# A change to a kernel

A Trainium2 kernel in raw Bass. Each change is traced through the code before it is run; then its result is given, and at the end why.

## The inputs

From the reference program:

~~~python
D_MODEL = 1024
BATCH = 1
SEQ = 1024
DEPTH = 1
PLE_DIM = 256
MIX_WIDTH = D_MODEL
POOL_WIDTH = MIX_WIDTH // 2
POOL_WINDOWS = (2, 4, 8, 16)
N_POOL_GROUPS = len(POOL_WINDOWS)
POOL_GROUP = POOL_WIDTH // N_POOL_GROUPS
HEAD_DIM = 64
ATTN_WIDTH = MIX_WIDTH - POOL_WIDTH
N_Q_HEADS = ATTN_WIDTH // HEAD_DIM
N_KV_HEADS = 2
GQA_GROUP = N_Q_HEADS // N_KV_HEADS
KV_WIDTH = N_KV_HEADS * HEAD_DIM
IN_WIDTH = POOL_WIDTH + ATTN_WIDTH + 2 * KV_WIDTH
WINDOW = 128
BLOCK = 128
D_FF = 4 * D_MODEL
LN_EPS = 1e-5
DEEPNORM_ALPHA = (2 * DEPTH) ** 0.25
DEEPNORM_BETA = (8 * DEPTH) ** -0.25
NEG_INF = -1e30
CHUNK = 64
N_PREV_CHUNKS = 8
BAND = (N_PREV_CHUNKS + 1) * CHUNK
H_A = 8
H_B = 8
W_A = H_A * HEAD_DIM
W_B = H_B * HEAD_DIM
W_MIX = W_A + W_B
W_IN = 3 * W_MIX
REL_CLIP = 128
SB_BLOCK = 128
D_FF_2 = 2816
CONV_WIDTH = 3
N_MOD = 6
EPS = 1e-6
_drawn_inputs = setup_inputs
def setup_inputs(seed=0):
    out = dict(first_inputs(seed))
    for name, value in second_inputs(seed + 1).items():
        if name != "x":
            out[name + "_2"] = value
    return out
def setup_inputs(seed=0):
    import zlib
    import numpy as np
    out = dict(_drawn_inputs(seed))
    spreads = {}
    factors = {'attn_sinks': 8.0, 'ln1_b': 2.676, 'b_ple_gate': 8.0, 'conv_b_2': 5.569}
    for name, (base, spread) in spreads.items():
        noise = np.random.default_rng([zlib.crc32(name.encode()), seed]).standard_normal(out[name].shape)
        drawn = base * np.exp(spread * noise) if base else spread * noise
        out[name] = __import__('jax').numpy.asarray(drawn.astype(out[name].dtype))
    for name, factor in factors.items():
        out[name] = (out[name] * factor).astype(out[name].dtype)
    return out
~~~

## The kernel

This version passes the check below. Parts that the changes do not touch are left out, as marked.

~~~python
import concourse.bass as bass
from concourse import mybir
from contextlib import ExitStack
F32 = mybir.dt.float32
F32R = mybir.dt.float32r
I32 = mybir.dt.int32
ALU = mybir.AluOpType
ACT = mybir.ActivationFunctionType
ds = bass.ds
P = 128
D = 1024
S = 1024
KT = D // P
RT = S // P
HB = 512
# ... lines 16 to 18 left out
QSCALE = 0.125
DFF = 4096
DFF2 = 2816
W1 = 2
WA = 5
# ... lines 24 to 38 left out
        rows, at = [], list(loads)
# ... lines 40 to 45 left out
        per = [at[0] - loads[0], at[1] - loads[1]]
# ... lines 47 to 53 left out
SEG = stream_table()
class Chain:
    def __init__(self, eng, sem):
        self.eng, self.sem, self.base, self.n, self.at = eng, sem, 0, 0, None
    def enter(self, i, per):
        self.base += self.n
        self.at, self.per, self.n = i, per, 0
    def leave(self, times):
        assert self.n == self.per, (self.n, self.per)
        self.base, self.at, self.n = self.base + times * self.per, None, 0
    def link(self, ins):
        ins.then_inc(self.sem, 1)
        self.n += 1
        if self.at is None:
            self.eng.wait_ge(self.sem, self.base + self.n)
        else:
# ... lines 70 to 77 stand in the diff
    out = out[0]
    ctx = ExitStack()
    with ctx:
        ctx.enter_context(nc.allow_non_contiguous_dma("per-feature vectors go to partitions"))
        def sem(name):
            return ctx.enter_context(nc.semaphore(name))
# ... lines 84 to 88 left out
        def place(name, shape, dt, at):
            return nc.alloc_sbuf_tensor_at(name, shape, dt, offset=at)
        KB = 1024
        R_T = region(64 * KB)
        R_A = region(32 * KB)
        R_H = region(32 * KB)
        R_M = region(32 * KB)
        R_S = region(20 * KB)
        R_W = region(10 * KB)
        R_B = region(26 * KB)
# ... lines 99 to 103 left out
        actT_hi = place("actT_hi", [P, KT, S], F32R, R_T)
        actT_lo = place("actT_lo", [P, KT, S], F32R, R_T + 32 * KB)
        acc = place("acc", [P, RT, D], F32, R_A)
        ypool = place("ypool", [P, 4, S], F32, R_A)
        o1 = place("o1", [P, RT, HB], F32, R_A + 16 * KB)
        hid_hi = place("hid_hi", [P, 4, S], F32R, R_H)
        hid_lo = place("hid_lo", [P, 4, S], F32R, R_H + 16 * KB)
        rows2 = place("rows2", [P, RT, D], F32, R_H)
# ... lines 112 to 124 stand in the diff
        evac = place("evac", [P, 2, S], F32, R_B)
        row_a = place("row_a", [P, D], F32, R_B + 8 * KB)
# ... lines 127 to 140 left out
        prob1 = place("prob1", [P, 2, 2 * P], F32, R_B + 8 * KB)
        pT1_hi = place("pT1_hi", [P, 2, 2 * P], F32R, R_B + 10 * KB)
        pT1_lo = place("pT1_lo", [P, 2, 2 * P], F32R, R_B + 12 * KB)
        NA = WA * P
        prob2 = place("prob2", [P, 2, NA], F32, R_B)
        pT2_hi = place("pT2_hi", [P, 2, NA], F32R, R_B + 5 * KB)
        pT2_lo = place("pT2_lo", [P, 2, NA], F32R, R_B + 10 * KB)
        bias2 = place("bias2", [P, 2, NA], F32, R_B + 15 * KB)
        bias_up = place("bias_up", [P, 2, NA], F32, R_B + 20 * KB)
        logit = place("logit", [P, 3, HB], F32, R_B)
# ... lines 151 to 159 left out
        ident = small("ident", [P, P])
# ... lines 161 to 192 left out
        wcnt_i = small("wcnt_i", [P, 16], I32)
# ... lines 194 to 199 stand in the diff
        w_ready = sem("w_ready")
        tile_done = sem("tile_done")
        m_rows = sem("m_rows")
        t_free = sem("t_free")
        x_used = sem("x_used")
        m_free = sem("m_free")
# ... lines 206 to 211 stand in the diff
        setup = sem("setup")
# ... lines 213 to 220 left out
        v_done = sem("v_done")
        s_done = sem("s_done")
        nm_ready = sem("nm_ready")
        p_ready = sem("p_ready")
        pt_done = sem("pt_done")
        pt_hi_s = sem("pt_hi_s")
        pt_lo_s = sem("pt_lo_s")
        pv_done = sem("pv_done")
# ... lines 229 to 238 left out
        o_done = sem("o_done")
# ... lines 240 to 262 left out
        bias_rdy = sem("bias_rdy")
        b_s = sem("b_s")
        b_l = sem("b_l")
# ... lines 266 to 273 left out
        b_pv = sem("b_pv")
# ... lines 275 to 279 left out
        TILE = {n: SEG[n]["tile"] for n in SEG}
        CH = {n: SEG[n]["chunk"] for n in SEG}
        UN = {n: SEG[n]["unit"] for n in SEG}
# ... lines 283 to 287 left out
        BSTEPS = [(hh, hf, kt) for hh in range(2) for hf in range(2) for kt in range(4 * hf + 3, -1, -1)]
        NB = len(BSTEPS)
# ... lines 290 to 295 stand in the diff
            w_in_t = w_in.rearrange("(k p) n -> p k n", p=P)
# ... lines 297 to 299 left out
            in2_t = w_in2.rearrange("(k p) n -> p k n", p=P)
            up_t = w_up.rearrange("(k p) n -> p k n", p=P)
            def raw_k(slot, a, b):
                return raw[:, slot, a * P:b * P].rearrange("p (k n) -> p k n", n=P)
# ... lines 304 to 329 left out
            with sp.Fori(0, SEG["ff"]["n"]) as i:
                for c, (u, slot, _, _) in enumerate(SEG["ff"]["rows"]):
# ... lines 332 to 334 left out
                    else:
                        sp.dma_start(raw[:, slot, 0:D], w_ff2[ds((i * 4 + (c - 4)) * P, P), :]).then_inc(raw_in[slot], 16)
            with sp.Fori(0, SEG["gate"]["n"]) as i:
                for c, (u, slot, _, _) in enumerate(SEG["gate"]["rows"]):
# ... lines 339 to 350 stand in the diff
            def up_units(name, i, i0):
                nh = sum(r_[0] == "S" for r_ in SEG[name]["rows"]) // 2
                for c, (u, slot, _, _) in enumerate(SEG[name]["rows"]):
                    room(name, None if isinstance(i, int) else i, c)
                    if u == "S":
                        col = i * (4 * P) + ((c // 2) * P + (c % 2) * DFF2 + i0 * 4 * P)
# ... lines 357 to 364 left out
        def _(pool):
# ... lines 366 to 404 left out
            def split(name, i, c):
                seg = SEG[name]
                u, slot, load, t = seg["rows"][c]
                g, size = UN[name] + c, (10 * P if name == "gate" else 8 * P)
                at = 0 if i is None else i
                def val(per, base):
                    return base if i is None else at * per + base
                pool.wait_ge(raw_in[slot], val(seg["per"][slot], load))
                if u == "M":
# ... lines 414 to 428 stand in the diff
                src = raw[:, slot, 0:size]
                nk = size // P
                pool.tensor_tensor(hi.rearrange("p (k n) -> p k n", n=P), src.rearrange("p (k n) -> p k n", n=P),
                                   ones[:, :].unsqueeze(1).to_broadcast([P, nk, P]), ALU.mult).then_inc(split_hi, 1)
# ... lines 433 to 438 stand in the diff
                else:
                    with pool.Fori(0, SEG[name]["n"]) as i:
# ... lines 441 to 443 left out
        def _(pe):
            pe.wait_ge(consts, 1)
            def passes(out_ap, a_hi, a_lo, b_hi, b_lo, start, stop, check=False):
                pe.matmul(out_ap, a_hi, b_hi, start=start, stop=False, skip_group_check=check)
                pe.matmul(out_ap, a_hi, b_lo, start=False, stop=False, skip_group_check=check)
                return pe.matmul(out_ap, a_lo, b_hi, start=False, stop=stop, skip_group_check=check)
# ... lines 450 to 466 left out
            def tile(i, per_u, u, per_t, t, rows=None):
                pe.wait_ge(w_ready, i * per_u + (u + 1))
                if not isinstance(i, int) or t + per_t * i >= 2:
                    pe.wait_ge(t_free, i * per_t + (t - 1))
                if rows is not None:
                    pe.wait_ge(m_free, i * 8 + rows)
                tile_mm(t % 2).then_inc(tile_done, 1)
# ... lines 474 to 489 left out
            def pool_mix(g):
# ... lines 491 to 494 left out
                for half in range(2):
                    last = passes(pt[:, half, :], pwr_hi[:, g, :], pwr_lo[:, g, :],
# ... lines 497 to 531 stand in the diff
                        last = passes(pt[:, hh, qt * 64:(qt + 1) * 64], pT_hi[:, s % 2, j * P:(j + 1) * P],
                                      pT_lo[:, s % 2, j * P:(j + 1) * P], v_hi[:, kt, 64 * hh:64 * hh + 64],
# ... lines 534 to 542 stand in the diff
                outputs(15)
            pe.wait_ge(tp_lo, TPJ["x"] + 16)
            for t in range(6):
                tile(0, 0, t, 0, t)
                if t == 5:
# ... lines 548 to 561 stand in the diff
                    pe.wait_ge(w_ready, u + 4 * c + 4)
                    for r in range(RT):
# ... lines 564 to 628 left out
                gate_back(i, 1)
# ... lines 630 to 640 stand in the diff
                    if hh:
                        pe.wait_ge(bias_cp, i * 4 + (2 * pp + hh))
                    for c0 in range(0, NA, HB):
                        c1 = min(c0 + HB, NA)
# ... lines 645 to 660 stand in the diff
                    hh, hf, kt = BSTEPS[s]
# ... lines 662 to 669 stand in the diff
                    _, n, co = bcols(hf, kt)
# ... lines 671 to 674 left out
                    last = pe.matmul(o, tri[:, which, :], sp_lo[:, s % 2, 0:n], start=False, stop=True,
                                     skip_group_check=True)
                    if sm is not None:
                        last.then_inc(sm, 1)
# ... lines 679 to 684 stand in the diff
                        last = passes(pt[:, hh, qt * 64:(qt + 1) * 64], wt_hi[:, s % 2, j * P:(j + 1) * P],
                                      wt_lo[:, s % 2, j * P:(j + 1) * P], v_hi[:, kt, 64 * hh:64 * hh + 64],
                                      v_lo[:, kt, 64 * hh:64 * hh + 64], s % 12 == 0 and j == 0, False, True)
                    last.then_inc(b_pv, 1)
                scores(0)
# ... lines 690 to 695 stand in the diff
                            sums_of(s - 2, 1, None)
                    if 1 <= s <= NB:
                        at(b_sp, s)
# ... lines 699 to 712 stand in the diff
            pe.wait_ge(gb_rows, 2)
# ... lines 714 to 732 left out
        def _(act):
# ... lines 734 to 769 left out
            def tile_out(i, per, t, buf, func=ACT.Copy, **kw):
                act.wait_ge(tile_done, i * per + (t + 1))
                if not isinstance(i, int) or t + per * i >= 2:
                    act.wait_ge(x_used, i * per + (t - 1))
                act.activation(buf[:, t % 2, :], pd[:, t % 2, :], func, **kw).then_inc(t_free, 1)
# ... lines 775 to 777 left out
            for t in range(5):
                tile_out(0, 0, t, evac_att)
                if t:
                    act.wait_ge(pool_mm, t)
# ... lines 782 to 788 stand in the diff
                    act.activation(prob[:, s % 2, 0:n], prob[:, s % 2, 0:n], ACT.Exp, bias=nmx[:, s:s + 1],
                                   accum_out=den[:, s:s + 1]).then_inc(p_ready, 1)
                def parts(s):
                    n = (min(s % 8, W - 1) + 1) * P
# ... lines 793 to 813 stand in the diff
            for g in range(4):
                act.activation(actT_hi[:, g, :], ypool[:, g, :], ACT.Copy).then_inc(yp_hi, 1)
# ... lines 816 to 854 left out
            def row_squares(n0):
# ... lines 856 to 858 left out
                act.wait_ge(sq_done, n0 + RT)
                act.activation(rms[:, 0:8], ssq[:, 0:8], ACT.Sqrt, bias=eps[:, 1:2], scale=1.0 / D)\
                    .then_inc(ss_done, 1)
# ... lines 862 to 890 stand in the diff
                    if s < NB:
                        n = cols(s)
# ... lines 893 to 899 stand in the diff
                        act.activation(logit[:, (s - 2) % 3, 0:n], logit[:, (s - 2) % 3, 0:n], ACT.Exp)\
                            .then_inc(b_w, 1)
                    if s < NB:
                        n = cols(s)
                        at(b_t, s + 1)
                        act.activation(soft[:, s % 2, 0:n], soft[:, s % 2, 0:n], ACT.Exp).then_inc(b_exp, 1)
# ... lines 906 to 917 stand in the diff
# ... lines 918 to 959 left out
        def _(dve):
            ch = Chain(dve, vchain)
            link = ch.link
            def split(hi, lo, src, sem_):
                link(dve.tensor_copy(hi, src))
                dve.tensor_tensor(lo, src, hi.bitcast(F32), ALU.subtract).then_inc(sem_, 1)
# ... lines 966 to 990 left out
            for g in range(4):
# ... lines 992 to 1005 left out
                dve.sem_inc(x_used, 1)
                if g:
# ... lines 1008 to 1027 stand in the diff
                    if sinks is None:
                        dve.tensor_scalar(nmx[:, s:s + 1], mx[:, s:s + 1], -1.0, None, ALU.mult)\
                            .then_inc(nm_ready, 1)
                    else:
                        h = sinks + 4 * (s // 8)
                        dve.tensor_scalar(nmx[:, s:s + 1], mx[:, s:s + 1], sink[:, h:h + 1], -1.0,
                                          ALU.max, ALU.mult).then_inc(nm_ready, 1)
# ... lines 1035 to 1047 stand in the diff
                    link(dve.tensor_tensor(den[:, :], den[:, :], sden[:, :], ALU.add))
                link(dve.reciprocal(rinv[:, :], den[:, :]))
                for hh in range(2):
                    last = dve.tensor_tensor(o_out(hh), pt[:, hh, :].rearrange("p (r c) -> p r c", c=64),
# ... lines 1052 to 1062 stand in the diff
                    .then_inc(yp_lo, 1)
# ... lines 1064 to 1162 left out
            def scaled_rows(n, rd):
                dve.wait_ge(ss_done, n)
                link(dve.reciprocal(rinv[:, 0:8], rms[:, 0:8]))
                for r in range(RT):
                    last = dve.tensor_scalar(rows2[:, r, :], acc[:, r, :], rinv[:, r:r + 1], None, ALU.mult)
# ... lines 1168 to 1196 stand in the diff
                    return n, co, kt >= 4 * hf, 2 + (hh * 2 + hf) % 2
                for s in range(NB + 2):
                    if s >= 2:
                        n, co, onto, bank = geo(s - 2)
                        lg = logit[:, (s - 2) % 3, 0:n]
                        at(b_c, s - 1)
                        ins = dve.tensor_tensor(lg, lg, pt[:, bank, co:co + n], ALU.subtract)
                        if onto:
                            link(ins)
                            ins = dve.tensor_tensor(lg[:, 0:P], lg[:, 0:P], drop[:, :], ALU.add)
# ... lines 1207 to 1221 left out
                    if s >= 2:
                        z = s - 2
# ... lines 1224 to 1240 stand in the diff
                col = 16 + n if n < 8 else 40 + n - 8
# ... lines 1242 to 1251 left out
            def gated_row(r, row_gate, gt, mf, sem_wait):
                sem_wait()
                dve.wait_ge(m_free, mf)
# ... lines 1255 to 1260 stand in the diff
                    gated_row(r, row_a, gated1, 8 * ch_ + r, lambda: dve.wait_ge(m_rows, 8 * ch_ + r + 1))
# ... lines 1262 to 1266 left out
            def up_tiles(name, i, nh):
                for j in range(nh):
                    dve.wait_ge(x_used, i * 8 + (TILE[name] + 2 * j))
                    for v in range(2):
# ... lines 1271 to 1278 left out
                        ins = dve.scalar_tensor_tensor(out=y[:, 2:S], in0=u[:, 0:S - 2], scalar=cw[:, 0, ds(f, 1)],
# ... lines 1280 to 1330 left out
~~~

## The check

Each version is built for the chip and then run in the instruction-level simulator with its race detector on. The run must end, and the outputs must be finite and agree with the reference within bounds. A version can fail by a data race, a semaphore race, a deadlock, NaN or inf, wrong values, a read of memory that it has not written, or a refusal by the build. The simulator fills memory that was never written with NaN and refuses most reads of bytes that still belong to an earlier tile.

## Change 1, to the kernel above

~~~diff
--- before.py
+++ after.py
@@ -70,8 +70,7 @@
             self.eng.wait_ge(self.sem, self.at * self.per + (self.base + self.n))
 def build(nc, x, p, w_in, w_pool, pool_scale, attn_sinks, w_out, ln1_g, ln1_b, w_ff1, w_ff2,
           ln2_g, ln2_b, w_ple, w_ple_gate, b_ple_gate, c_2, w_ada_2, b_ada_2, w_in_2, rel_rev,
-          g_a_2, g_b_2, w_out_2, w_up_2, conv_w_2, conv_b_2, w_down_2, final_g_2, out,
-          stop=99):
+          g_a_2, g_b_2, w_out_2, w_up_2, conv_w_2, conv_b_2, w_down_2, final_g_2, out):
     x, p, w_in, w_pool, w_out = x[0], p[0, 0], w_in[0], w_pool[0], w_out[0]
     w_ff1, w_ff2, w_ple, w_ple_gate = w_ff1[0], w_ff2[0], w_ple[0], w_ple_gate[0]
     w_ada, w_in2, w_out2, w_up, w_down = w_ada_2[0], w_in_2[0], w_out_2[0], w_up_2[0], w_down_2[0]
@@ -112,13 +111,18 @@
         p_rows = place("p_rows", [P, RT, 256], F32, R_H + 8 * KB)
         mv_hi = place("mv_hi", [P, 4, D], F32R, R_M)
         mv_lo = place("mv_lo", [P, 4, D], F32R, R_M + 16 * KB)
-        q_hi = place("q_hi", [P, S], F32R, R_M)
-        q_lo = place("q_lo", [P, S], F32R, R_M + 4 * KB)
-        k_hi = place("k_hi", [P, S], F32R, R_M + 8 * KB)
-        k_lo = place("k_lo", [P, S], F32R, R_M + 12 * KB)
-        v_hi = place("v_hi", [P, RT, P], F32R, R_M + 16 * KB)
-        v_lo = place("v_lo", [P, RT, P], F32R, R_M + 20 * KB)
+        def qkv_set(name, q_at, kv_at):
+            return dict(
+                q=(place(f"q_hi{name}", [P, S], F32R, q_at), place(f"q_lo{name}", [P, S], F32R, q_at + 4 * KB)),
+                k=(place(f"k_hi{name}", [P, S], F32R, kv_at), place(f"k_lo{name}", [P, S], F32R, kv_at + 4 * KB)),
+                v=(place(f"v_hi{name}", [P, RT, P], F32R, kv_at + 8 * KB),
+                   place(f"v_lo{name}", [P, RT, P], F32R, kv_at + 12 * KB)))
+        att1 = [qkv_set("1a", R_M, R_H + 8 * KB)]
+        att1.append(dict(att1[0], q=(place("q_hi1b", [P, S], F32R, R_H + 24 * KB),
+                                     place("q_lo1b", [P, S], F32R, R_H + 28 * KB))))
+        att2 = [qkv_set("2a", R_M, R_M + 8 * KB), qkv_set("2b", R_A, R_A + 8 * KB)]
         evac_att = place("evac_att", [P, 2, S], F32, R_M + 24 * KB)
+        v_cols = place("v_cols", [P, S], F32, R_A + 24 * KB)
         st_hi = place("st_hi", [P, 2, 10, P], F32R, R_S)
         st_lo = place("st_lo", [P, 2, 10, P], F32R, R_S + 10 * KB)
         raw = place("raw", [P, 2, 10 * P], F32, R_W)
@@ -194,6 +198,8 @@
         assert top[0] <= nc.sbuf_usable_end, top[0]
         pd = ctx.enter_context(nc.psum_tensor("pd", [P, 2, 2 * HB], F32))
         pt = ctx.enter_context(nc.psum_tensor("pt", [P, 4, HB], F32))
+        x_mid = nc.dram_tensor("x_mid", [S, D], F32).ap()
+        ptT = pt[:, 2:4, :].rearrange("p a b -> p (a b)")
         ext = nc.dram_tensor("rel_ext", [8, 768], F32)
         raw_in = [sem("raw_in0"), sem("raw_in1")]
         split_hi = sem("split_hi")
@@ -206,6 +212,11 @@
         tp_done = sem("tp_done")
         tp_hi = sem("tp_hi")
         tp_lo = sem("tp_lo")
+        jb_done = sem("jb_done")
+        jb_hi = sem("jb_hi")
+        jb_lo = sem("jb_lo")
+        mid_out = sem("mid_out")
+        mid_in = sem("mid_in")
         x_in = sem("x_in")
         x_back = [sem(f"x_back{r}") for r in range(RT)]
         consts = sem("consts")
@@ -290,6 +301,25 @@
         def bcols(hf, kt):
             q0 = max(kt * P, hf * HB)
             return q0, (hf + 1) * HB - q0, q0 - hf * HB
+        JOBS1 = [("Q", 0), ("Q", 1)]
+        JOBS2 = [("V", 0), ("V", 1), ("Q", 0), ("Q", 1), ("K", 0), ("K", 1), ("T", 0), ("T", 1)]
+        NJ1, NJ2, NL2 = len(JOBS1), len(JOBS2), 6
+        def job_plan(jobs, before, steps, total):
+            work = [(e, kind, half, k) for e, (kind, half) in enumerate(jobs) if kind != "T" for k in range(KT)]
+            parts = [[] for _ in range(total)]
+            rest = work[before:]
+            for g, w in enumerate(rest):
+                parts[g * steps // len(rest)].append(w)
+            for e, (kind, half) in enumerate(jobs):
+                if kind == "T":
+                    parts[total - 2 + half].append((e, kind, half, KT - 1))
+            return work[:before], parts
+        PLAN1 = job_plan(JOBS1, 0, 14, 16)
+        PLAN_A = job_plan(JOBS2, KT, 14, 16)
+        PLAN_B = job_plan(JOBS2, 0, 21, NB)
+        PLAN_ALONE = job_plan(JOBS2, 0, 14, 16)
+        def ended(part):
+            return [(e, kind, half) for e, kind, half, k in part if k == KT - 1]
         block = ctx.enter_context(nc.Block())
         @block.sync
         def _(sp):
@@ -339,12 +369,15 @@
                     room("gate", i, c)
                     sp.dma_start(raw_k(slot, 0, 8), gate_t[:, :, ds((i * 2 + c) * P, P)]).then_inc(raw_in[slot], 16)
                     sp.dma_start(raw_k(slot, 8, 10), ple_t[:, :, ds((i * 2 + c) * P, P)]).then_inc(raw_in[slot], 16)
+            sp.wait_ge(x_used, TILE["in2a"])
+            for r in range(RT):
+                sp.dma_start(x_mid[r * P:(r + 1) * P, :], acc[:, r, :]).then_inc(mid_out, 16)
             for name, base in (("in2a", 0), ("in2b", 1536)):
                 with sp.Fori(0, SEG[name]["n"]) as i:
                     for c, (u, slot, _, _) in enumerate(SEG[name]["rows"]):
                         room(name, i, c)
-                        col = i * (2 * P) + (base + (c // 3) * P + (c % 3) * 512)
-                        sp.dma_start(raw_k(slot, 0, 8), in2_t[:, :, ds(col, P)]).then_inc(raw_in[slot], 16)
+                        at = (base + (c + 2) % 3 * 512) // P + c // 3
+                        sp.dma_start(raw_k(slot, 0, 8), in2_t[:, :, ds((i * 2 + at) * P, P)]).then_inc(raw_in[slot], 16)
             for c, (u, slot, _, _) in enumerate(SEG["out2"]["rows"]):
                 room("out2", None, c)
                 sp.dma_start(raw[:, slot, 0:D], w_out2[c * P:(c + 1) * P, :]).then_inc(raw_in[slot], 16)
@@ -414,15 +447,20 @@
                     m = c - sum(r_[0] != "M" for r_ in seg["rows"])
                     j, ch = m % 4, CH[name] + m // 4
                     if name == "out" and m == 0:
-                        pool.wait_ge(pv_done, 64)
+                        pool.wait_ge(s_done, 48)
                     if name == "out2" and m == 0:
-                        pool.wait_ge(b_pv, 4 * NB)
+                        pool.wait_ge(b_pv, 3 * NB)
                     if j == 0 and ch > 0:
                         pool.wait_ge(m_rows, val(8, 8 * ch))
                     hi, lo = mv_hi[:, j, :], mv_lo[:, j, :]
                 else:
                     T = TILE[name] + t
-                    if i is not None or T >= 2:
+                    if name in ("in2a", "in2b"):
+                        w = T - TILE["in2a"] - 2
+                        pool.wait_ge(jb_done, val(2 * NJ2, 4 * NJ1 + NJ2 * (w // 3) + 2 * (w % 3) + 2))
+                    elif name == "in" and T >= 8:
+                        pool.wait_ge(jb_done, NJ1 * (T - 7))
+                    elif i is not None or T >= 2:
                         pool.wait_ge(tile_done, val(seg["tiles"], T - 1))
                     hi = st_hi[:, T % 2, 0:size // P, :].rearrange("p k n -> p (k n)")
                     lo = st_lo[:, T % 2, 0:size // P, :].rearrange("p k n -> p (k n)")
@@ -433,6 +471,8 @@
                 pool.wait_ge(split_hi, val(seg["units"], g + 1))
                 pool.tensor_tensor(lo, src, hi.bitcast(F32), ALU.subtract).then_inc(w_ready, 1)
             for name in order:
+                if name == "in2a":
+                    pool.wait_ge(tile_done, TILE["in2a"])
                 if SEG[name]["n"] == 1:
                     for c in range(SEG[name]["units"]):
                         split(name, None, c)
@@ -497,35 +537,77 @@
                                   d_hi[:, half * HB:(half + 1) * HB], d_lo[:, half * HB:(half + 1) * HB],
                                   True, True)
                 last.then_inc(pool_mm, 1)
-            def v_rows(t, n, i=0, per=0):
-                pe.wait_ge(t_free, i * 6 + (t + 1))
+            def v_rows(t):
+                pe.wait_ge(t_free, t + 1)
                 for r in range(RT):
                     last = pe.transpose(pt[:, 2 + r // 4, (r % 4) * P:(r % 4 + 1) * P],
                                         evac_att[:, t % 2, r * P:(r + 1) * P], ident[:, :])
                 last.then_inc(v_done, 1)
-            def soft_pair(W, prob, pT_hi, pT_lo, st, i=0, per=0):
+            def product(bank, slot, half, k):
+                return passes(pd[:, 0, bank * HB:(bank + 1) * HB], st_hi[:, slot, k, :], st_lo[:, slot, k, :],
+                              actT_hi[:, k, half * HB:(half + 1) * HB], actT_lo[:, k, half * HB:(half + 1) * HB],
+                              k == 0, k == KT - 1)
+            def jobs1(j, part):
+                for e, _, half, k in part:
+                    if k == 0:
+                        if half == 0:
+                            pe.wait_ge(w_ready, 7 + j)
+                        if j:
+                            pe.wait_ge(jb_lo, NJ1 * j + e - 1)
+                    last = product(half, j % 2, half, k)
+                    if k == KT - 1:
+                        last.then_inc(jb_done, 1)
+            def jobs2(i, q, part):
+                for e, kind, half, k in part:
+                    if k == 0 or kind == "T":
+                        if kind != "T" and half == 0:
+                            pe.wait_ge(w_ready, i * 6 + (UN["in2a"] + 3 * q + e // 2 + 1))
+                        if e in (2, 3):
+                            pe.wait_ge(jb_hi, i * (2 * NJ2) + (4 * NJ1 + NJ2 * q + e - 1))
+                        elif e < 2:
+                            pe.wait_ge(jb_lo, i * (2 * NL2) + (4 * NJ1 + NL2 * q + e - 1))
+                        else:
+                            pe.wait_ge(jb_lo, i * (2 * NL2) + (4 * NJ1 + NL2 * q + e - 3))
+                    if kind == "T":
+                        for r in range(4):
+                            last = pe.transpose(pd[:, 0, half * HB + r * P:half * HB + (r + 1) * P],
+                                                v_cols[:, (4 * half + r) * P:(4 * half + r + 1) * P], ident[:, :])
+                    else:
+                        last = product(half, (3 * q + e // 2) % 2, half, k)
+                    if k == KT - 1:
+                        last.then_inc(jb_done, 1)
+            def soft_pair(W, prob, pT_hi, pT_lo, kv, st, i, per, pair, qk_ready, v_ready, before, beside):
+                (q_hi, q_lo), (k_hi, k_lo), (v_hi, v_lo) = kv["q"], kv["k"], kv["v"]
                 def scores(s):
                     hh, qt = s // 8, s % 8
                     n = min(qt, W - 1) + 1
                     k0 = (qt - n + 1) * P
-                    if s >= 2:
-                        pe.wait_ge(pt_lo_s, i * per + (st + s - 1))
+                    if s >= 1:
+                        pe.wait_ge(nm_ready, i * per + (st + s))
+                    else:
+                        qk_ready()
                     b = slice(64 * hh, 64 * hh + 64)
                     for c0 in range(0, n * P, HB):
                         c1 = min(c0 + HB, n * P)
-                        last = passes(pd[:, s % 2, c0:c1], q_hi[b, qt * P:(qt + 1) * P],
+                        last = passes(pd[:, 1, c0:c1], q_hi[b, qt * P:(qt + 1) * P],
                                       q_lo[b, qt * P:(qt + 1) * P], k_hi[b, k0 + c0:k0 + c1],
                                       k_lo[b, k0 + c0:k0 + c1], True, True)
                     last.then_inc(s_done, 1)
                 def turn(s):
                     pe.wait_ge(p_ready, i * per + (st + s + 1))
+                    if s >= 1:
+                        pe.wait_ge(pt_lo_s, i * per + (st + s))
                     for j in range(min(s % 8, W - 1) + 1):
-                        last = pe.transpose(pd[:, s % 2, j * P:(j + 1) * P],
+                        last = pe.transpose(ptT[:, j * P:(j + 1) * P],
                                             prob[:, s % 2, j * P:(j + 1) * P], ident[:, :])
                     last.then_inc(pt_done, 1)
                 def outputs(s):
                     hh, qt = s // 8, s % 8
                     n = min(qt, W - 1) + 1
+                    if s == 0:
+                        v_ready()
+                        if st or pair:
+                            pe.wait_ge(o_done, i * 2 + pair)
                     pe.wait_ge(pt_lo_s, i * per + (st + s + 1))
                     for j in range(n):
                         kt = qt - n + 1 + j
@@ -534,9 +616,11 @@
                                       v_lo[:, kt, 64 * hh:64 * hh + 64], j == 0, j == n - 1)
                     last.then_inc(pv_done, 1)
                 scores(0)
+                before()
                 for s in range(16):
                     if s + 1 < 16:
                         scores(s + 1)
+                    beside(s)
                     turn(s)
                     if s:
                         outputs(s - 1)
@@ -548,14 +632,19 @@
                     pool_mix(3)
                 elif 1 <= t <= 3:
                     pool_mix(t - 1)
-            v_rows(5, 0)
+            v_rows(5)
+            pe.wait_ge(t_free, 6)
+            for part in PLAN1[1]:
+                jobs1(0, part)
+            def nothing(s=0):
+                pass
             for j in range(4):
-                if j:
-                    pe.wait_ge(x_used, 6 + j)
-                tile(0, 0, 6 + j, 0, 6 + j)
-                pe.wait_ge(x_used, 7 + j)
-                soft_pair(W1, prob1, pT1_hi, pT1_lo, 16 * j)
+                soft_pair(W1, prob1, pT1_hi, pT1_lo, att1[j % 2], 16 * j, 0, 0, j,
+                          lambda: pe.wait_ge(jb_lo, NJ1 * j + 2),
+                          lambda: pe.wait_ge(x_used, 6),
+                          nothing, lambda s: jobs1(j + 1, PLAN1[1][s]) if j < 3 else None)
             pe.wait_ge(o_done, 4)
+            pe.sem_inc(tile_done, 4)
             transposes("o1", o1, range(4))
             def out_chunks(ch, u, hi, lo, name, tiles):
                 for c in range(2):
@@ -630,11 +719,6 @@
             pe.wait_ge(row_rd, 1)
             transposes("m1", rows2, range(8))
             pe.wait_ge(tp_lo, TPJ["m1"] + 16)
-            def proj(name, i, pp):
-                for c in range(3):
-                    tile(i, 6, UN[name] + 3 * pp + c, 6, TILE[name] + 3 * pp + c)
-                v_rows(TILE[name] + 3 * pp + 2, 0, i)
-                pe.wait_ge(x_used, i * 6 + (TILE[name] + 3 * pp + 3))
             def bias_flip(i, pp):
                 pe.wait_ge(bias_in, i * 32 + (16 * pp + 16))
                 for hh in range(2):
@@ -645,16 +729,23 @@
                         last = pe.matmul(pt[:, 2 + c0 // HB, 0:c1 - c0], flip[:, :], bias_up[:, hh, c0:c1],
                                          start=True, stop=True)
                     last.then_inc(bias_mm, 1)
+            pe.wait_ge(t_free, TILE["in2a"])
+            for part in PLAN_ALONE[1]:
+                jobs2(0, 0, part)
+            def a_ready(i, pp, n):
+                pe.wait_ge(jb_lo, i * (2 * NL2) + (4 * NJ1 + NL2 * pp + n))
             with pe.Fori(0, 2) as i:
                 for pp in range(2):
-                    proj("in2a", i, pp)
-                    bias_flip(i, pp)
-                    pe.wait_ge(bias_rdy, i * 4 + (2 * pp + 2))
-                    soft_pair(WA, prob2, pT2_hi, pT2_lo, 64 + 16 * pp, i, 32)
-            def stick_pair(i, pp):
-                st, per = NB * pp, 2 * NB
+                    def before():
+                        jobs2(i, pp + 1, PLAN_A[0])
+                        bias_flip(i, pp)
+                    soft_pair(WA, prob2, pT2_hi, pT2_lo, att2[pp], 64 + 16 * pp, i, 32, 4 + pp,
+                              lambda: a_ready(i, pp, 4), lambda: a_ready(i, pp, 6),
+                              before, lambda s: jobs2(i, pp + 1, PLAN_A[1][s]))
+            def stick_pair(pair, kv):
+                (q_hi, q_lo), (k_hi, k_lo), (v_hi, v_lo) = kv["q"], kv["k"], kv["v"]
                 def at(sem_, n):
-                    pe.wait_ge(sem_, i * per + (st + n))
+                    pe.wait_ge(sem_, NB * pair + n)
                 def seg(s):
                     return BSTEPS[s][0] * 2 + BSTEPS[s][1]
                 def scores(s):
@@ -662,8 +753,10 @@
                     q0, n, _ = bcols(hf, kt)
                     if s >= 2:
                         at(b_l, s - 1)
+                    elif s == 0:
+                        pe.wait_ge(jb_lo, 4 * NJ1 + NL2 * (4 + pair) + 4)
                     b = slice(64 * hh, 64 * hh + 64)
-                    passes(pd[:, s % 2, 0:n], k_hi[b, kt * P:(kt + 1) * P], k_lo[b, kt * P:(kt + 1) * P],
+                    passes(pd[:, 1, (s % 2) * HB:(s % 2) * HB + n], k_hi[b, kt * P:(kt + 1) * P], k_lo[b, kt * P:(kt + 1) * P],
                            q_hi[b, q0:q0 + n], q_lo[b, q0:q0 + n], True, True).then_inc(b_s, 1)
                 def sums_of(s, which, sm):
                     hh, hf, kt = BSTEPS[s]
@@ -679,6 +772,9 @@
                 def outputs(s):
                     hh, hf, kt = BSTEPS[s]
                     q0, n, _ = bcols(hf, kt)
+                    if s == 0:
+                        pe.wait_ge(jb_lo, 4 * NJ1 + NL2 * (5 + pair))
+                        pe.wait_ge(o_done, 8 + pair)
                     at(b_ws, s + 1)
                     for j in range(n // P):
                         qt = q0 // P + j
@@ -690,6 +786,8 @@
                 for s in range(NB + 2):
                     if s + 1 < NB:
                         scores(s + 1)
+                    if s < NB and pair < 3:
+                        jobs2(0, 5 + pair, PLAN_B[1][s])
                     if 2 <= s:
                         at(b_sub, s - 1)
                         if s - 1 < NB and seg(s - 1) == seg(s - 2):
@@ -699,14 +797,13 @@
                         sums_of(s - 1, 0, b_c)
                     if 2 <= s:
                         outputs(s - 2)
-            with pe.Fori(0, 2) as i:
-                for pp in range(2):
-                    proj("in2b", i, pp)
-                    stick_pair(i, pp)
+            for pair in range(4):
+                stick_pair(pair, att2[pair % 2])
             for n in range(16):
                 pe.wait_ge(diag_rdy, n + 1)
                 if n == 0:
                     pe.wait_ge(o_done, 12)
+                    pe.sem_inc(tile_done, 24)
                 pe.matmul(pt[:, n // 4, (n % 4) * P:(n % 4 + 1) * P], ones[:, :], diag[:, :],
                           start=True, stop=True).then_inc(bc_mm, 1)
             pe.wait_ge(row_rd, 2)
@@ -782,7 +879,21 @@
                     act.activation(ypool[:, t - 1, :], pt[:, 0:2, :].rearrange("p a b -> p (a b)"), ACT.Copy,
                                    scale=pscale[:, t - 1:t]).then_inc(pool_out, 1)
             tile_out(0, 0, 5, evac_att)
-            def soft_pair(prob, pT_hi, W, st, sinks, i=0, per=0):
+            def job_hi(i, n, kv, ends):
+                for e, kind, half in ends:
+                    act.wait_ge(jb_done, i * (2 * NJ2) + (n + e + 1))
+                    src = pd[:, 0, half * HB:(half + 1) * HB]
+                    cols = slice(half * HB, (half + 1) * HB)
+                    if kind == "V":
+                        act.activation(v_cols[:, cols], src, ACT.Copy).then_inc(jb_hi, 1)
+                    elif kind == "T":
+                        act.activation(kv["v"][0][:, 4 * half:4 * half + 4, :].rearrange("p a b -> p (a b)"),
+                                       src, ACT.Copy).then_inc(jb_hi, 1)
+                    elif kind == "Q":
+                        act.activation(kv["q"][0][:, cols], src, ACT.Copy, scale=QSCALE).then_inc(jb_hi, 1)
+                    else:
+                        act.activation(kv["k"][0][:, cols], src, ACT.Copy).then_inc(jb_hi, 1)
+            def soft_pair(prob, pT_hi, W, st, sinks, i, per, jobs):
                 def exps(s):
                     n = (min(s % 8, W - 1) + 1) * P
                     act.wait_ge(nm_ready, i * per + (st + s + 1))
@@ -793,21 +904,28 @@
                     act.wait_ge(pt_done, i * per + (st + s + 1))
                     if s >= 2:
                         act.wait_ge(pv_done, i * per + (st + s - 1))
-                    act.activation(pT_hi[:, s % 2, 0:n], pd[:, s % 2, 0:n], ACT.Copy).then_inc(pt_hi_s, 1)
+                    act.activation(pT_hi[:, s % 2, 0:n], ptT[:, 0:n], ACT.Copy).then_inc(pt_hi_s, 1)
                 for s in range(16):
                     exps(s)
                     if s:
                         parts(s - 1)
+                        jobs(s - 1)
                 parts(15)
+                jobs(15)
                 if sinks is not None:
                     for hh in range(2):
                         h = sinks + 4 * hh
                         act.activation(sden[:, 8 * hh:8 * hh + 8], nmx[:, 8 * hh:8 * hh + 8], ACT.Exp,
                                        bias=sink[:, h:h + 1]).then_inc(sink_e, 1)
+            for part in PLAN1[1]:
+                job_hi(0, 0, att1[0], ended(part))
             for j in range(4):
-                tile_out(0, 0, 6 + j, evac_att, scale=QSCALE)
-                soft_pair(prob1, pT1_hi, W1, 16 * j, j)
+                if j:
+                    act.wait_ge(o_done, j)
+                soft_pair(prob1, pT1_hi, W1, 16 * j, j, 0, 0,
+                          lambda s: job_hi(0, NJ1 * (j + 1), att1[(j + 1) % 2], ended(PLAN1[1][s])) if j < 3 else None)
             act.wait_ge(o_done, 4)
+            act.sem_inc(t_free, 4)
             act.dma_start(row_a[:, :], spread(ln1_g, 0, D)).then_inc(gb_in, 16)
             act.dma_start(row_b[:, :], spread(ln1_b, 0, D)).then_inc(gb_in, 16)
             act.wait_ge(tile_done, 10)
@@ -862,29 +980,29 @@
             act.wait_ge(x_used, TILE["in2a"])
             row_squares(0)
             tp_scaled("m1", lambda k: modT[:, 8 + k:9 + k], lambda k: modT[:, k:k + 1])
-            def proj_out(name, i, pp):
-                t = TILE[name] + 3 * pp
-                tile_out(i, 6, t, evac_att, scale=QSCALE)
-                tile_out(i, 6, t + 1, evac_att)
-                tile_out(i, 6, t + 2, evac_att)
             rel_ap = rel_rev
             act.dma_start(ext.ap()[:, 511:767], rel_ap[:, 0:256]).then_inc(ext_in, 16)
             act.dma_start(ext.ap()[:, 0:511].unsqueeze(2), bass.AP(rel_rev.tensor, 0, [[257, 8], [0, 511], [1, 1]])).then_inc(ext_in, 16)
             act.wait_ge(ext_in, 32)
+            act.wait_ge(mid_out, 16 * RT)
+            for part in PLAN_ALONE[1]:
+                job_hi(0, 4 * NJ1, att2[0], ended(part))
             with act.Fori(0, 2) as i:
                 for pp in range(2):
+                    def jobs(part):
+                        job_hi(i, 4 * NJ1 + NJ2 * (pp + 1), att2[(pp + 1) % 2], ended(part))
+                    act.wait_ge(o_done, i * 2 + (4 + pp))
                     act.dma_start(bias_up[:, :, :], bass.AP(ext, i * (4 * 768) + 2 * pp * 768,
                                                             [[1, P], [768, 2], [1, NA]])).then_inc(bias_in, 16)
-                    proj_out("in2a", i, pp)
+                    jobs(PLAN_A[0])
                     for hh in range(2):
                         act.wait_ge(bias_mm, i * 4 + (2 * pp + hh + 1))
                         act.activation(bias2[:, hh, :], pt[:, 2:4, :].rearrange("p a b -> p (a b)")[:, 0:NA],
                                        ACT.Copy).then_inc(bias_cp, 1)
-                    soft_pair(prob2, pT2_hi, WA, 64 + 16 * pp, None, i, 32)
-            def stick_pair(i, pp):
-                st, per = NB * pp, 2 * NB
+                    soft_pair(prob2, pT2_hi, WA, 64 + 16 * pp, None, i, 32, lambda s: jobs(PLAN_A[1][s]))
+            def stick_pair(pair):
                 def at(sem_, n):
-                    act.wait_ge(sem_, i * per + (st + n))
+                    act.wait_ge(sem_, NB * pair + n)
                 def cols(s):
                     return bcols(*BSTEPS[s][1:])[1]
                 for s in range(NB + 2):
@@ -893,7 +1011,8 @@
                         at(b_s, s + 1)
                         if s >= 3:
                             at(b_ws, s - 2)
-                        act.activation(logit[:, s % 3, 0:n], pd[:, s % 2, 0:n], ACT.Copy).then_inc(b_l, 1)
+                        act.activation(logit[:, s % 3, 0:n], pd[:, 1, (s % 2) * HB:(s % 2) * HB + n], ACT.Copy)\
+                            .then_inc(b_l, 1)
                     if s >= 2:
                         at(b_sub, s - 1)
                         n = cols(s - 2)
@@ -906,12 +1025,15 @@
                         at(b_exp, s + 1)
                         act.activation(soft[:, s % 2, 0:n], soft[:, s % 2, 0:n], ACT.Ln, bias=1.0)\
                             .then_inc(b_ln, 1)
+                    if 1 <= s <= NB and pair < 3:
+                        job_hi(0, 4 * NJ1 + NJ2 * (5 + pair), att2[(pair + 1) % 2], ended(PLAN_B[1][s - 1]))
             act.preload_act_table_set("natural_log_exp_and_others")
-            with act.Fori(0, 2) as i:
-                for pp in range(2):
-                    proj_out("in2b", i, pp)
-                    stick_pair(i, pp)
+            for pair in range(4):
+                act.wait_ge(o_done, 8 + pair)
+                stick_pair(pair)
             act.wait_ge(o_done, 12)
+            act.sem_inc(t_free, 24)
+            act.dma_start(acc[:, :, :], x_mid.rearrange("(r p) n -> p r n", p=P)).then_inc(mid_in, 16)
             for n in range(16):
                 r, h = n // 2, n % 2
                 if n >= 2:
@@ -1008,20 +1130,35 @@
                     dve.wait_ge(pool_mm, g)
                 split(d_hi[:, :], d_lo[:, :], src, d_ready)
             dve.wait_ge(t_free, 5)
-            split(k_hi[:, :], k_lo[:, :], evac_att[:, 0, :], x_used)
-            def v_split(i, n, per):
-                dve.wait_ge(v_done, i * per + n)
-                split(v_hi[:, :, :].rearrange("p a b -> p (a b)"), v_lo[:, :, :].rearrange("p a b -> p (a b)"),
-                      pt[:, 2:4, :].rearrange("p a b -> p (a b)"), x_used)
-            v_split(0, 1, 0)
-            def soft_pair(prob, pT_hi, pT_lo, W, bias_ap, st, sinks, o_out, i=0, per=0):
+            split(att1[0]["k"][0][:, :], att1[0]["k"][1][:, :], evac_att[:, 0, :], x_used)
+            dve.wait_ge(v_done, 1)
+            split(att1[0]["v"][0][:, :, :].rearrange("p a b -> p (a b)"),
+                  att1[0]["v"][1][:, :, :].rearrange("p a b -> p (a b)"), ptT[:, :], x_used)
+            def job_lo(i, n, kv, ends):
+                for e, kind, half in ends:
+                    if kind == "V":
+                        continue
+                    dve.wait_ge(jb_hi, i * (2 * NJ2) + (n + e + 1))
+                    src = pd[:, 0, half * HB:(half + 1) * HB]
+                    cols = slice(half * HB, (half + 1) * HB)
+                    if kind == "Q":
+                        hi, lo = kv["q"]
+                        dve.scalar_tensor_tensor(out=lo[:, cols], in0=src, scalar=QSCALE, in1=hi[:, cols].bitcast(F32),
+                                                 op0=ALU.mult, op1=ALU.subtract).then_inc(jb_lo, 1)
+                    elif kind == "K":
+                        hi, lo = kv["k"]
+                        dve.tensor_tensor(lo[:, cols], src, hi[:, cols].bitcast(F32), ALU.subtract).then_inc(jb_lo, 1)
+                    else:
+                        hi, lo = (t_[:, 4 * half:4 * half + 4, :].rearrange("p a b -> p (a b)") for t_ in kv["v"])
+                        dve.tensor_tensor(lo, src, hi.bitcast(F32), ALU.subtract).then_inc(jb_lo, 1)
+            def soft_pair(prob, pT_hi, pT_lo, W, bias_ap, st, sinks, o_out, i, per, jobs):
                 def top(s):
                     n = (min(s % 8, W - 1) + 1) * P
                     dve.wait_ge(s_done, i * per + (st + s + 1))
                     if s >= 2:
                         dve.wait_ge(pt_done, i * per + (st + s - 1))
                     dve.memset(nmx[:, s:s + 1], 0.0)
-                    link(dve.tensor_tensor_reduce(out=prob[:, s % 2, 0:n], in0=pd[:, s % 2, :][:, 0:n],
+                    link(dve.tensor_tensor_reduce(out=prob[:, s % 2, 0:n], in0=pd[:, 1, 0:n],
                                                   in1=bias_ap(s // 8)[:, W * P - n:W * P], scale=1.0,
                                                   scalar=-3e38, op0=ALU.add, op1=ALU.max,
                                                   accum_out=mx[:, s:s + 1]))
@@ -1035,13 +1172,15 @@
                 def low(s):
                     n = (min(s % 8, W - 1) + 1) * P
                     dve.wait_ge(pt_hi_s, i * per + (st + s + 1))
-                    dve.tensor_tensor(pT_lo[:, s % 2, 0:n], pd[:, s % 2, 0:n], pT_hi[:, s % 2, 0:n].bitcast(F32),
+                    dve.tensor_tensor(pT_lo[:, s % 2, 0:n], ptT[:, 0:n], pT_hi[:, s % 2, 0:n].bitcast(F32),
                                       ALU.subtract).then_inc(pt_lo_s, 1)
                 for s in range(16):
                     top(s)
                     if s:
                         low(s - 1)
+                        jobs(s - 1)
                 low(15)
+                jobs(15)
                 dve.wait_ge(pv_done, i * per + (st + 16))
                 if sinks is not None:
                     dve.wait_ge(sink_e, 2 * (sinks + 1))
@@ -1052,11 +1191,14 @@
                                              rinv[:, 8 * hh:8 * hh + 8].unsqueeze(2).to_broadcast([P, 8, 64]),
                                              ALU.mult)
                 last.then_inc(o_done, 1)
+            for part in PLAN1[1]:
+                job_lo(0, 0, att1[0], ended(part))
             for j in range(4):
-                dve.wait_ge(t_free, 7 + j)
-                split(q_hi[:, :], q_lo[:, :], evac_att[:, j % 2, :], x_used)
                 soft_pair(prob1, pT1_hi, pT1_lo, W1, lambda hh: bias1[:, j + 4 * hh, :], 16 * j, j,
-                          lambda hh: o1[:, :, (j + 4 * hh) * 64:(j + 4 * hh + 1) * 64])
+                          lambda hh: o1[:, :, (j + 4 * hh) * 64:(j + 4 * hh + 1) * 64], 0, 0,
+                          lambda s: job_lo(0, NJ1 * (j + 1), att1[(j + 1) % 2], ended(PLAN1[1][s]))
+                          if j < 3 else None)
+            dve.sem_inc(x_used, 4)
             for g in range(4):
                 dve.wait_ge(yp_hi, g + 1)
                 dve.tensor_tensor(actT_lo[:, g, :], ypool[:, g, :], actT_hi[:, g, :].bitcast(F32), ALU.subtract)\
@@ -1168,29 +1310,25 @@
                 last.then_inc(row_rd, 1)
             scaled_rows(1, 1)
             tp_lo_scaled("m1")
-            def proj_split(name, i, pp, nv):
-                t = TILE[name] + 3 * pp
-                for n, (hi, lo) in enumerate(((q_hi, q_lo), (k_hi, k_lo))):
-                    dve.wait_ge(t_free, i * 6 + (t + n + 1))
-                    split(hi[:, :], lo[:, :], evac_att[:, (t + n) % 2, :], x_used)
-                v_split(i, nv + pp, 2)
             def rows_of(i, col):
                 return rows2[:, :, ds(i * 256 + col, 64)]
+            for part in PLAN_ALONE[1]:
+                job_lo(0, 4 * NJ1, att2[0], ended(part))
             with dve.Fori(0, 2) as i:
-                ch.enter(i, 2 * (3 + 16 + 1))
+                ch.enter(i, 2 * (16 + 1))
                 for pp in range(2):
-                    proj_split("in2a", i, pp, 2)
                     dve.wait_ge(bias_cp, i * 4 + (2 * pp + 2))
                     dve.memset(bias2[0:64, :, 576:640], -BIG).then_inc(bias_rdy, 1)
                     dve.memset(bias2[64:128, :, 0:64], -BIG).then_inc(bias_rdy, 1)
                     dve.wait_ge(bias_rdy, i * 4 + (2 * pp + 2))
                     soft_pair(prob2, pT2_hi, pT2_lo, WA, lambda hh: bias2[:, hh, :], 64 + 16 * pp, None,
-                              lambda hh: rows_of(i, (2 * pp + hh) * 64), i, 32)
+                              lambda hh: rows_of(i, (2 * pp + hh) * 64), i, 32,
+                              lambda s: job_lo(i, 4 * NJ1 + NJ2 * (pp + 1), att2[(pp + 1) % 2],
+                                               ended(PLAN_A[1][s])))
             ch.leave(2)
-            def stick_pair(i, pp):
-                st, per = NB * pp, 2 * NB
+            def stick_pair(pair):
                 def at(sem_, n):
-                    dve.wait_ge(sem_, i * per + (st + n))
+                    dve.wait_ge(sem_, NB * pair + n)
                 def geo(s):
                     hh, hf, kt = BSTEPS[s]
                     _, n, co = bcols(hf, kt)
@@ -1224,17 +1362,16 @@
                         n = geo(z)[0]
                         at(b_w, z + 1)
                         split(wt_hi[:, z % 2, 0:n], wt_lo[:, z % 2, 0:n], logit[:, z % 3, 0:n], b_ws)
+                    if 1 <= s <= NB and pair < 3:
+                        job_lo(0, 4 * NJ1 + NJ2 * (5 + pair), att2[(pair + 1) % 2], ended(PLAN_B[1][s - 1]))
                 at(b_pv, NB)
                 for hh in range(2):
-                    last = dve.tensor_copy(rows_of(i, HB + (2 * pp + hh) * 64),
+                    last = dve.tensor_copy(rows_of(0, HB + (2 * pair + hh) * 64),
                                            pt[:, hh, :].rearrange("p (r c) -> p r c", c=64))
                 last.then_inc(o_done, 1)
-            with dve.Fori(0, 2) as i:
-                ch.enter(i, 2 * (3 + 24 * 3 + 16 * 2))
-                for pp in range(2):
-                    proj_split("in2b", i, pp, 6)
-                    stick_pair(i, pp)
-            ch.leave(2)
+            for pair in range(4):
+                stick_pair(pair)
+            dve.sem_inc(x_used, 24)
             for n in range(16):
                 if n:
                     dve.wait_ge(bc_mm, n)
@@ -1255,6 +1392,7 @@
                 link(dve.tensor_tensor(gt[:, :], pdr(r), row_gate[:, :], ALU.mult))
                 dve.tensor_tensor(acc[:, r, :], acc[:, r, :], gt[:, :], ALU.add).then_inc(m_free, 1)
             dve.wait_ge(gb_rows, 2)
+            dve.wait_ge(mid_in, 16)
             for c in range(2):
                 for r in range(RT):
                     ch_ = CH["out2"] + c
~~~

### Trace

1. Hunks in order.
- `stop` leaves the signature.
- The q/k/v tiles become `att1` (q at R_M and R_H+24K, shared k/v at R_H+8K..24K) and `att2` (R_M 0..24K, R_A 0..24K). `v_cols` is at R_A+24K.
- New: DRAM `x_mid`, view `ptT` (pt banks 2,3), semaphores `jb_*`, `mid_*`.
- `job_plan` spreads projections over attention steps.
- SP dumps `acc` to `x_mid` and reorders columns to V,Q,K.
- Pool's waits become `s_done 48`, `b_pv 3*NB`, `jb_done`.
- PE puts jobs in pd[:,0], scores in pd[:,1], transposed probabilities in ptT.
- ACT and DVE gain `job_hi`/`job_lo`; both Fori loops over in2b are unrolled; `sem_inc` bumps 4 and 24; ACT reloads `acc`.

2. Space. R_H: 8+16+8=32K. R_A: 24+4=28K. R_M: 24K plus evac_att 8K. All fit their regions.

3. Does the early mv write hit live q? mv covers all of R_M. In layer 1 only `att1[0]["q"]` and evac_att lie there. Pairs 0 and 2 use it; pair 2's last score raises `s_done` to 48, and pair 3 reads R_H+24K. evac_att's readers finished before `x_used` 6, which PE waits for in `outputs(0)`. In layer 2, `b_pv` 3*24=72 ends pair 2, and pair 3 uses R_A. Both gates hold.

4. Layer 1 staging. Tile 8 replaces tile 6 in slot 0: `jb_done >= NJ1*(8-7)=2`, pair 0's two jobs. Tile 9 waits for 4. `jobs1(j)` waits `w_ready` 7+j, unit 6+j, slot j%2. Its bank wait is `jb_lo >= 2j+e-1`: for j=1, e=0 this is 1, the prior half-0 job. The numbers match.

5. Is layer 1's K ready when scores(0) waits only on `jb_lo` 2? DVE issues the k split and v split before `job_lo`, and the Trainium skill gives VectorE a strict FIFO queue, so the later increments follow the k writes. V has its own `x_used` 6 (4 pool groups, k, v). turn(0) overwrites ptT only after `p_ready` 1, which needs `nm_ready` from DVE after the v split read ptT.

6. Softmax ring with a single score buffer. scores(s+1) waits `nm_ready` st+s+1, after the reduction that reads pd[:,1] was waited for by `link`. turn(s) waits `p_ready` s+1 and `pt_lo_s` s, so low(s-1) finished with ptT. DVE runs top(s), low(s-1); ACT runs exps(s), parts(s-1). top(s) needs scores(s), issued before turn(s-1). At s=0, 7 and 15 no cycle appears. Outputs into banks 0,1 wait `o_done` at s=0.

7. Can a job wait inside `beside(s)` for a job ended in the same part? Such a wait would deadlock, since its evacuation follows turn(s). PLAN_A has 40 units over 14 steps: V1 parts 0–2, Q0 2–5, Q1 5–8, K0 8–10, K1 11–13, T at 14,15. Q0 needs V0 (done in `before`), Q1 at 5 needs V1 (2), K0 at 8 needs Q0 (5), K1 at 11 needs Q1 (8), T0 at 14 needs K0 (10), T1 needs K1 (13). PLAN_B: V0 0–3, V1 3–6, Q0 7–10, Q1 10–13, K0 14–17, K1 17–20, T 22,23; every gap is at least three parts. No circular wait results.

8. Counts in `jobs2`. Per set `jb_hi` gains 8 and `jb_lo` 6. e=2 waits `jb_hi` base+1 (V0); e=4 waits `jb_lo` +1 (Q0); e=6 waits +3 (K0); e=0 waits the old T0 at 6q-1. T reads `v_cols`, whose ACT writes were seen through the `jb_hi` waits of e=2,3. Pool: in2a i=1,t=0 gives w=-2, w//3=-1, w%3=1, so 16+8-8+4=20, the end of tile 4's Q (8+8+4). w=0 gives 10, tile 0's V. The first two tiles have `tile_done >= TILE["in2a"]`. Slot parity (3q+e//2)%2 needs an even `TILE["in2a"]`; the table is left out.

9. Bias in ptT: `bias_flip` follows the previous outputs(15), which waited `pt_lo_s`; turn(0) waits `p_ready`, which ACT raises after both bias copies. ACT waits `o_done` i*2+4+pp before replacing `bias_up` and bias2. DVE waits `bias_rdy` before top. The removed PE wait on `bias_rdy` is not needed, because PE does not read bias2.

10. acc loan. SP dumps after `x_used` TILE["in2a"], the wait ACT uses before squaring acc. ACT waits `mid_out` 128, all eight DMAs, before the first `v_cols` write; DVE's row reads precede `row_rd`, hence the m1 transposes and `jb_done`. The reload follows `o_done` 12, when all PE reads of R_A are over, and DVE waits `mid_in` 16 before adding to acc. The DRAM round trip is ordered through ACT's own waits.

11. Stick pairs. scores s uses bank s%2 of pd[:,1] after `b_l` s-1; a new pair's first two follow `b_ws` NB. Outputs wait T (`NL2*(5+pair)`) and `o_done` 8+pair. Set 4 comes from Fori i=1, pp=1 into att2[0], which stick pair 0 reads. Jobs of pair p overwrite the set of pair p-1, whose reads come earlier in PE order. Could the hidden DVE lines producing `soft` still read pd[:, s%2]? Those lines are left out and are untouched.

12. Chain and bumps. Per pair 16 reductions plus one reciprocal give 2*17; `leave(2)` matches. After it, links use plain counts. Bumps of 4 (tiles 6–9) and 24 (two loops of two by six) are added to `tile_done`, `t_free` and `x_used`, PE and ACT after `o_done`. Pool's later tile waits are reached.

13. Operands. `scalar_tensor_tensor` takes one PSUM input and one SBUF input. Jobs accumulate over KT in one bank each while other groups start only in other banks, so a start clears no open group: the Trainium skill limits the clear to the written bank and quadrants. DVE reads the bank after `jb_hi`, so no bank collision with ACT.

14. Weighing. No printed line yields a fault. The riskiest access is V written into `v_cols` over live acc, closed by `act.wait_ge(mid_out, 16 * RT)` and the `row_rd` chain. What remains is in lines left out, such as other users of R_H and `soft`. The forecast is a pass.

Verdict before the run: it passes the check (chance of passing: 77 in 100).

### Result

The version passed the check.

## Why change 1 passed

A near version read memory that it had not written, or went out of bounds:

~~~text
RuntimeError: Attempt to read data for sbuf tensor k_hi1b_68 (id: 25) accessed memory that's potentially conflicting with
  - k_hi1a_62 (line 89, 
~~~

From that version to this one:

~~~diff
--- before.py
+++ after.py
@@ -118,5 +118,7 @@
                 v=(place(f"v_hi{name}", [P, RT, P], F32R, kv_at + 8 * KB),
                    place(f"v_lo{name}", [P, RT, P], F32R, kv_at + 12 * KB)))
-        att1 = [qkv_set("1a", R_M, R_H + 8 * KB), qkv_set("1b", R_H + 24 * KB, R_H + 8 * KB)]
+        att1 = [qkv_set("1a", R_M, R_H + 8 * KB)]
+        att1.append(dict(att1[0], q=(place("q_hi1b", [P, S], F32R, R_H + 24 * KB),
+                                     place("q_lo1b", [P, S], F32R, R_H + 28 * KB))))
         att2 = [qkv_set("2a", R_M, R_M + 8 * KB), qkv_set("2b", R_A, R_A + 8 * KB)]
         evac_att = place("evac_att", [P, 2, S], F32, R_M + 24 * KB)
~~~

The easiest place to break was the K and V that all four layer 1 pairs share. DVE writes them once, under one name: `split(att1[0]["k"][0][:, :], att1[0]["k"][1][:, :], evac_att[:, 0, :], x_used)`, with V the same. PE reads them through `att1[j % 2]`, so pairs 1 and 3 use `att1[1]`. That entry is `dict(att1[0], q=...)`: only q is a new placement, and k and v are the same tensor handles that DVE wrote.

The near version built the second entry with `qkv_set("1b", R_H + 24 * KB, R_H + 8 * KB)`. It placed `k_hi1b` on the bytes of `k_hi1a`, and no printed line writes K under that name, because the layer 1 jobs produce only Q. The message names exactly this pair: a read of `k_hi1b_68` conflicts with `k_hi1a_62`. The reader is likely pair 1's `scores(0)`, the first read of K through `att1[1]`.

The deciding rule comes from the check and the message: most reads of bytes that still belong to another tile are refused. Both names gave the same address, shape and dtype, so this is a matter of naming. The near version on a chip is not run.

Ordering also holds: the k split precedes `job_lo` on DVE, and PE waits for `jb_lo`.

The trace in hindsight. Steps 4, 7, 8 and 12 recount correctly: `jb_done` 2 and 4 for tiles 8 and 9, PLAN_A parts 0–2 to 11–13, PLAN_B gaps of 3 to 5, Pool's 20 and 10, and 2*17 links.

Step 5 came nearest. It ordered the K and V writes before their reads, but asked nothing about the name under which pairs 1 and 3 read them; step 1 only called k/v "shared". The near version shows that this name was a real risk. Step 14 put the riskiest access at `v_cols` instead.

Steps 8 and 11 left the parity of `TILE["in2a"]` and the writer of `soft` to left-out lines; the pass settles both for the simulator.

To carry over. When a change gives double buffers to part of a set of tiles, check that each part written only once is read through the same tensor handle, since a second placement on the same bytes counts as another tile to this checker.
